# A change to a kernel

A Trainium2 kernel in raw Bass. Each change is traced through the code before it is run; then its result is given, and at the end why.

## The inputs

From the reference program:

~~~python
D_MODEL = 2048
BATCH = 1
SEQ = 256
DEPTH = 1
HEAD_DIM = 128
GRID_W = 64
Q_BLOCK = 128
EPS = 1e-6
A_HEADS = D_MODEL // (2 * HEAD_DIM)
A_KV_HEADS = A_HEADS // 4
A_GROUP = A_HEADS // A_KV_HEADS
A_ROPE_THETA = 10000.0
AXIAL_DIM = HEAD_DIM // 2
B_VDIM = 2 * HEAD_DIM
B_HEADS = D_MODEL // (2 * B_VDIM)
PARTIAL_ROPE_DIM = HEAD_DIM // 4
PARTIAL_ROPE_THETA = 500000.0
A_Q = A_HEADS * HEAD_DIM
A_KV = A_KV_HEADS * HEAD_DIM
B_QK = B_HEADS * 2 * HEAD_DIM
B_V = B_HEADS * B_VDIM
D_IN = A_Q + 2 * A_KV + 2 * B_QK + B_V
D_MIX = A_Q + B_V
D_FF = 5632
DEPTH_2 = 2
CTX_LEN = 256
POOL_WIDTH = D_MODEL // 4
CONV_WIDTH = D_MODEL // 4
NA_WIDTH = D_MODEL - POOL_WIDTH - CONV_WIDTH
MIX_WIDTH = POOL_WIDTH + NA_WIDTH + CONV_WIDTH
POOL_WINDOWS = (2, 4, 8, 16)
POOL_GROUP = POOL_WIDTH // len(POOL_WINDOWS)
NA_HEAD_DIM = 64
NA_HEADS = NA_WIDTH // NA_HEAD_DIM
NA_KH = 8
NA_KW = 16
ROPE_THETA = 10000.0
CONV_K = 31
NORM_EPS = 1e-6
LN_EPS = 1e-5
OFF_A_V = 0
def setup_inputs(seed=0):
    out = dict(first_inputs(seed))
    for name, value in second_inputs(seed + 1).items():
        if name != "x":
            out[name + "_2"] = value
    return out
def setup_inputs(seed=0):
    import zlib
    import numpy as np
    out = dict(_drawn_inputs(seed))
    spreads = {}
    factors = {'ffn1_norm': 5.081,
     'mix_norm': 3.025,
     'a_q_norm': 8.0,
     'a_k_norm': 8.0,
     'b_q_norm': 4.934,
     'b_k_norm': 4.578,
     'b_subln': 5.887,
     'ffn2_norm': 8.0,
     'out_norm': 2.875,
     'ctx_2': 2.794,
     'b_mod_2': 8.0,
     'norm_g_2': 8.0,
     'pool_scale_2': 4.243,
     'na_rpb_2': 24.703,
     'conv_dw_b_2': 57.762,
     'conv_ln_g_2': 42.021,
     'conv_ln_b_2': 64.0,
     'conv_pw_b_2': 60.247,
     'final_norm_g_2': 21.201}
    for name, (base, spread) in spreads.items():
        noise = np.random.default_rng([zlib.crc32(name.encode()), seed]).standard_normal(out[name].shape)
        drawn = base * np.exp(spread * noise) if base else spread * noise
        out[name] = __import__('jax').numpy.asarray(drawn.astype(out[name].dtype))
    for name, factor in factors.items():
        out[name] = (out[name] * factor).astype(out[name].dtype)
    return out
~~~

## The kernel

This version passes the check below. Parts that the changes do not touch are left out, as marked.

~~~python
from contextlib import ExitStack
import numpy as np
import concourse.bass as bass
from concourse import mybir
F32 = mybir.dt.float32
F32R = mybir.dt.float32r
ACT = mybir.ActivationFunctionType
ALU = mybir.AluOpType
AX = mybir.AxisListType.X
P = 128
D = 2048
KT = D // P
L = 256
CH = 512
# ... lines 15 to 18 left out
HD = 128
# ... lines 20 to 22 left out
NA_H, NA_D = 16, 64
GRID = 64
RPB_R, RPB_C = 15, 31
# ... lines 26 to 34 left out
def rope_tables():
    t = np.arange(L, dtype=np.float32)
    rows, cols = np.floor(t / GRID).astype(np.float32), (t % GRID).astype(np.float32)
# ... lines 38 to 41 left out
    def pair(dim):
        r, c = table(rows, dim, 10000.0), table(cols, dim, 10000.0)
        return [np.concatenate([r[k], c[k]], 1) for k in range(2)]
    a = pair(64)
    b = table(t, 32, 500000.0)
    n = [np.tile(m, (1, 2)) for m in pair(32)]
# ... lines 48 to 56 left out
def bias_rows(rpb):
    q, k = np.arange(GRID)[:, None], np.arange(GRID)[None, :]
    first = np.clip(q - 8, 0, GRID - 16)
    cols = np.clip(k - q + RPB_C // 2, 0, RPB_C - 1)
    rows = np.arange(6)[None, :] + 5 - np.arange(2)[:, None]
    b = rpb[:, :, rows[:, None, :, None], cols[None, :, None, :]]
# ... lines 63 to 67 left out
def build(nc, a, out, xs_dram):
    ctx = ExitStack()
    with ctx:
        sem_names = """raw0 raw1 raw2 raw3 hi_made lo_made pieces_used acc_done acc_taken tp_done tg_full tg_hi
            tg_lo ss_made var_made sd_made const_in rows_in cols_made cols_taken gate_act dve_step
# ... lines 73 to 79 stand in the diff
        base = (nc.sbuf_base + 63) // 64 * 64
        top = [base]
        def at(name, offset, shape, dt=F32):
            top[0] = max(top[0], base + offset + 4 * int(np.prod(shape[1:])))
            return nc.alloc_sbuf_tensor_at(name, shape, dt, offset=base + offset)
        K1 = 1024
# ... lines 86 to 88 left out
        H = 32 * K1
        Q = 96 * K1
        h1 = [at("h1_hi", H, [P, KT, L], F32R), at("h1_lo", H + 16 * K1, [P, KT, L], F32R)]
        x1 = at("x1", H + 48 * K1, [P, 2, D])
        zst = at("zst", H, [P, KT, 2 * L])
# ... lines 94 to 97 left out
        oT_hi = at("oT_hi", H + 32 * K1, [P, KT, L], F32R)
        oT_lo = [at(f"oT_lo{k}", Q + (20 + 8 * k) * K1, [P, KT // 2, L], F32R) for k in range(2)]
        cb = [at("cb0", Q + 96 * K1, [P, 2, KH]), at("cb1", H + 40 * K1, [P, 2, KH])]
        mw = at("mw", H + 32 * K1, [P, 2, KH])
# ... lines 102 to 118 left out
        hT = [at("hT_hi", H, [P, KT, 2 * L], F32R), at("hT_lo", H + 32 * K1, [P, KT, 2 * L], F32R)]
# ... lines 120 to 124 left out
        qkvg = at("qkvg", Q, [P, 4, 4, 2 * CH])
# ... lines 126 to 131 left out
        fgain = at("fgain", Q + 64 * K1, [P, D])
        yT = at("yT", Q + 64 * K1, [P, 4, 2, YW])
        cv = at("cv", Q + 73 * K1, [P, 4, 2 * L])
        ya = at("ya", Q + 83 * K1, [P, 4, CH])
# ... lines 136 to 142 stand in the diff
        rn = at("rn", H + 18 * K1, [P, 2, 2, P])
        zb = at("zb", H + 31 * K1, [P, 2, CH])
        sT = at("sT", H + 35 * K1, [P, 2, CH])
        cpw = at("cpw", H + 23 * K1, [P, 4, CH])
        cpb = at("cpb", H + 21 * K1, [P, CH])
        ball = at("ball", H + 39 * K1, [P, NA_H * 6 * GRID + L])
        bias = ball[:, 0:NA_H * 6 * GRID].rearrange("p (h n) -> p h n", n=6 * GRID)
        nil = ball[:, NA_H * 6 * GRID:]
# ... lines 151 to 188 left out
        acc = [ctx.enter_context(nc.psum_tensor(f"acc{i}", [P, CH], F32)) for i in range(4)]
        tp = [ctx.enter_context(nc.psum_tensor(f"tp{i}", [P, CH], F32)) for i in range(2)]
        cgw = ctx.enter_context(nc.psum_tensor("cgw", [P, 2, CH], F32))
        cg = [cgw[:, i, :] for i in range(2)]
# ... lines 193 to 216 left out
        for ly in range(2):
# ... lines 218 to 257 left out
        def wait(eng, name, value):
            if not isinstance(value, int) or value > 0:
                eng.wait_ge(S[name], value)
# ... lines 261 to 282 left out
        def hi_piece(act, g):
# ... lines 284 to 286 left out
            wait(act, "pieces_used", g + 1 - RING)
            act.activation(hi[:, g % RING, :], raw_piece(g), ACT.Copy).then_inc(S["hi_made"], 1)
# ... lines 289 to 298 left out
        def chunk_pieces(pe, src, nt, p0, kts, bank, free, after=None, before=None):
# ... lines 300 to 319 left out
        def bank_done(eng, ph, nt, c, t, kts=16):
# ... lines 321 to 338 left out
        def pair_cols(lap, u, off, width):
            first = lap * P + (u * P + off)
            return slice(first, first + width)
# ... lines 342 to 367 left out
        def _(sp):
            def unit(g, src):
                wait(sp, "lo_made", 4 * ((g - RING) // 2) + g % 2 + 3 if g >= RING else 0)
                sp.dma_start(raw[:, g % RING, :].rearrange("p (j n) -> p j n", j=2), src).then_inc(S[f"raw{g % RING}"], 16)
            def mod_load(n):
                wait(sp, "mod_done", n - 1)
                ly, m = divmod(n, MODS)
                cols = slice(m // 2 * P, (m // 2 + 1) * P)
# ... lines 376 to 414 left out
            for ly in range(2):
# ... lines 416 to 418 left out
                wait(sp, "acc_taken", phases[f"ca{ly}"].taken)
# ... lines 420 to 429 left out
                sp.dma_start(cpw[:], a["conv_pw_2"][ly].rearrange("(k p) n -> p k n", p=P)).then_inc(S["cf_in"], 16)
                sp.dma_start(cpb[:], row_bc(a["conv_pw_b_2"][ly:ly + 1, :], CH)).then_inc(S["cf_in"], 16)
# ... lines 432 to 444 left out
        def _(act):
# ... lines 446 to 474 left out
            def square(junk, src, dst):
                wait(act, "sq_made", squares[0])
# ... lines 477 to 503 left out
            def gate_up(ph, ly, extra):
                def u_hi(c, f):
                    act.wait_ge(S["tp_done"], ph.groups + 2 * c + f + 1)
                    act.activation(uT[0][:, 4 * c + 2 * f:4 * c + 2 * f + 2, :], tp[f][:].rearrange("p (k n) -> p k n", n=L),
                                   ACT.Copy).then_inc(S["tg_hi"], 1)
                for c in range(FC):
# ... lines 510 to 515 left out
                    wait(act, "tp_done", ph.groups + 2 * c)
                    for t in range(2):
                        gate_done(act, ph, c, 0, t)
                        act.activation(ub[:, t], acc[t][:], ACT.Silu, scale=rs[:, t:t + 1]).then_inc(S["gate_act"], 1)
# ... lines 520 to 558 left out
            def exps(q):
                act.wait_ge(S["m_ready"], q + 1)
                if 2 <= q < 10:
                    act.wait_ge(S["cg_done"], q - 1)
                elif q >= 12:
                    act.wait_ge(S["cg_done"], 9 + (q - 12) // 2)
# ... lines 565 to 571 left out
            def pt_copy(k):
                act.wait_ge(S["cg_done"], k + 1)
                if k >= 2:
                    act.wait_ge(S["o_done"], k - 1)
                act.activation(pt1[:, k % 2], tp[0][:].rearrange("p (k n) -> p k n", n=L),
                               ACT.Copy).then_inc(S["cg_taken"], 1)
            def head_hi(q):
                act.wait_ge(S["o_done"], q + 1)
                act.activation(oT_hi[:, q, :], tp[1][:, 0:L], ACT.Copy).then_inc(S["oh_hi"], 1)
            head_squares = [0]
            def head_square(pos, t, h):
                n = head_squares[0]
                wait(act, "hq_made", n - 7)
# ... lines 585 to 588 left out
            def at1_side(s):
# ... lines 590 to 604 left out
                for g in now(T_AT, s - 5):
                    act.wait_ge(S["tq_done"], g + 1)
                    c0 = TG[g][2]
                    act.activation(qkT[:, c0:c0 + 2, :], cg[TG[g][3]][:].rearrange("p (k n) -> p k n", n=L),
                                   ACT.Copy).then_inc(S["tq_taken"], 1)
# ... lines 610 to 620 left out
                for h in now((155, 156, 166, 167), s):
                    act.wait_ge(S["tp_done"], g0 + h + 1)
                    act.activation(oT_hi[:, 8 + 2 * h:10 + 2 * h, :], cg[h % 2][:].rearrange("p (k n) -> p k n", n=L),
                                   ACT.Copy).then_inc(S["tg_hi"], 1)
# ... lines 625 to 689 left out
            def ca0_side(c, j):
# ... lines 691 to 694 left out
                if j in (5, 7):
                    t = (5, 7).index(j)
                    act.wait_ge(S["rs_made"], 5)
                    act.activation(x4[:, t], x1[:, t], ACT.Copy, scale=zs[:, t:t + 1]).then_inc(S["x4_in"], 1)
# ... lines 699 to 713 left out
            cgs = 12
            for ly in range(2):
                nt = NT[ly]
                z_side = (ca0_side, ca1_side)[ly]
                def ca_side(c, j, ly=ly, nt=nt, z_side=z_side):
# ... lines 719 to 727 left out
                    if c == 3 and j in (2, 3, 8, 9):
# ... lines 729 to 732 left out
                        act.activation(yT[:, k, 0:nt // 2, PAD:PAD + L],
                                       tp[k % 2][:, 0:nt * P].rearrange("p (s n) -> p s n", n=L),
                                       ACT.Copy).then_inc(S["yt_taken"], 1)
                    if c == 3 and j in (11, 12, 15, 16):
                        g = (11, 12, 15, 16).index(j)
                        act.wait_ge(S["pl_done"], 4 * ly + g + 1)
                        act.activation(pdT[:, g, 0:nt * P], cg[g % 2][:, 0:nt * P], ACT.Copy).then_inc(S["pl_taken"], 1)
# ... lines 740 to 743 left out
                    if c == 0 and 5 <= j < 5 + nt:
                        act.wait_ge(S["acc_taken"], phases[f"ca{ly}"].taken + 5 * nt)
                        act.activation(gC[:, j - 5], ca[:, 2, j - 5], ACT.Silu).then_inc(S["gc_made"], 1)
                for k, (nm_, _, n_, _) in enumerate(SEGS[ly]):
# ... lines 748 to 763 stand in the diff
                    k = (4 if ly else 0) + t
                    act.wait_ge(S["cz_done"], k + 1)
                    if t >= 2:
                        act.wait_ge(S["pw_done"], k - 1)
                    for c in range(4):
                        ins = act.activation(sT[:, t % 2, c * P:(c + 1) * P], cg[t % 2][:, c * P:(c + 1) * P], ACT.Silu,
# ... lines 770 to 778 stand in the diff
                        act.activation(pr[:, u % 2], pr[:, u % 2], ACT.Exp, bias=nm[:, u % 2, 0:1], scale=-1.0,
                                       accum_out=sm[:, u % 2, 0:1]).then_inc(S["p_made"], 1)
                    else:
                        for t in range(2):
                            ins = act.activation(pr[:, u % 2, t * L:(t + 1) * L], acc[u % 2][:, t * L:(t + 1) * L],
# ... lines 784 to 786 left out
                def na_pt(lap, u):
                    act.wait_ge(S["pt_done"], lap * U + (u0 + u + 1))
                    act.wait_ge(S["o_done"], lap * U + (12 + max(u0 + u - 1, 0)))
# ... lines 790 to 803 stand in the diff
                na_laps(act, step, nt)
                units += 8 * U
                cgs += 16
                def o_hi(n, ly=ly, nt=nt):
                    ph = phases[f"mx{ly}"]
                    act.wait_ge(S["tp_done"], ph.turns + n + 1)
                    act.activation(hT[0][:, kt_of(n), 0:nt * P], o_bank(nt, n), ACT.Copy).then_inc(S["tg_hi"], 1)
                def o2_side(c, j, ly=ly, nt=nt):
                    if c == 0 and j < 16:
                        o_hi(j)
                    for i in gate_at(nt, c, j - 6):
                        who, k = strip_of(nt, i)
                        act.wait_ge(S["gs_done"], 8 * ly + i + 1)
                        act.activation(gatb[:, who, k * CH:(k + 1) * CH], cg[i % 2][:], ACT.Copy).then_inc(S["gs_taken"], 1)
# ... lines 818 to 840 left out
            act.activation(x4[:, 0], x4[:, 0], ACT.Copy, scale=zs[:, 0:1]).then_inc(S["y_made"], 1)
# ... lines 842 to 845 left out
        def _(dve):
            link = Link(dve, S["dve_step"])
# ... lines 848 to 852 left out
            def sum_squares(nt):
# ... lines 854 to 857 left out
                dve.tensor_scalar(rs[:, 0:nt], ss[:, 0:nt], 1.0 / D, EPS, ALU.mult, ALU.add).then_inc(S["var_made"], 1)
# ... lines 859 to 870 left out
            def modulation(ly, c):
# ... lines 872 to 878 left out
                dve.scalar_tensor_tensor(out=mA[:, c], in0=mA[:, c], scalar=1.0, in1=vec[:, (3 + ly) * KT:(4 + ly) * KT],
                                         op0=ALU.add, op1=ALU.mult).then_inc(S["mods_made"], 1)
# ... lines 881 to 888 left out
            def z_diag(a, n):
                dve.wait_ge(S["rs_made"], norms[0])
                dve.tensor_tensor(sdg[:, 0:n], ident[:].unsqueeze(1).broadcast_to([P, n, P]),
                                  zs[:, a:a + n].unsqueeze(2).broadcast_to([P, n, P]), ALU.mult).then_inc(S["s_diag"], 1)
            def z_full(ph, src, n, streams):
                f0 = ph.fulls + later(streams)
                wait(dve, "tg_lo", ph.groups - ph.fulls + f0 + n - 1)
                cols = slice(streams[0] * L, (streams[-1] + 1) * L)
                dve.tensor_tensor(tm2[:, n % 2, cols], src[:, kt_of(n), cols], cg[0][:, cols], ALU.mult)\
                   .then_inc(S["tg_full"], 1)
            def z_lo(ph, n, streams):
                kt = kt_of(n)
                dve.wait_ge(S["tg_hi"], ph.groups + later(streams) + n + 1)
                for who in streams:
                    cols = slice(who * L, (who + 1) * L)
# ... lines 904 to 907 left out
            def mod_part(n):
# ... lines 909 to 911 left out
                wait(dve, "mod_done", n)
# ... lines 913 to 918 left out
            def gate_up(ph, gates, ly, extra):
                def u_lo(c, f):
                    cols = slice(4 * c + 2 * f, 4 * c + 2 * f + 2)
# ... lines 922 to 939 left out
            def down_proj(ph, ly, after):
                for c in range(4):
# ... lines 942 to 947 left out
                    for t in range(2):
                        bank_done(dve, ph, 2, c, t, DK)
                        xv = x1[:, t, c * CH:(c + 1) * CH]
                        dve.scalar_tensor_tensor(out=xv, in0=acc[2 * (c % 2) + t][:], scalar=0.5, in1=xv, op0=ALU.mult,
                                                 op1=ALU.add).then_inc(S["acc_taken"], 1)
# ... lines 953 to 967 left out
            dve.tensor_copy(vec[:], acc[0][:, 0:NV]).then_inc(S["cols_taken"], 1)
# ... lines 969 to 1010 left out
            def axial_tables(k):
                g = gbc[:, k].rearrange("p (b s n) -> p b s n", b=2, s=2)
                dve.tensor_tensor(tA[:, k, 0], ropa[:, 0], both_tiles(gbc[:, k], HD), ALU.mult)
                for t in range(2):
                    dst, sn = (v.rearrange("p (b s n) -> p b s n", b=2, s=2) for v in (tA[:, k, 1, t], ropa[:, 1, t]))
# ... lines 1016 to 1027 left out
            def swapped(pos, t):
                nh, k, x = 4 if pos else 2, int(pos in (0, 3, 5)), qk_src(pos, t)
                for hf in range(2):
                    if pos < 3:
                        xv, rv = (v.rearrange("p (h b s n) -> p h b s n", b=2, s=2, n=32) for v in (x, rp2[:, 0:nh * HD]))
                        sn = tA[:, k, 1, t].rearrange("p (b s n) -> p b s n", b=2, s=2)[:, :, hf, :]
                        ins = dve.tensor_tensor(rv[:, :, :, hf, :], xv[:, :, :, 1 - hf, :],
                                                sn.unsqueeze(1).broadcast_to([P, nh, 2, 32]), ALU.mult)
                    else:
                        d0, d1 = 16 * hf, 16 * (1 - hf)
                        xv, rv = x.rearrange("p (h n) -> p h n", n=HD), rp2[:, 0:nh * 32].rearrange("p (h n) -> p h n", n=32)
# ... lines 1039 to 1041 left out
            def rotated(pos, t):
                nh, k, x = 4 if pos else 2, int(pos in (0, 3, 5)), qk_src(pos, t)
                xv = x.rearrange("p (h n) -> p h n", n=HD)
# ... lines 1045 to 1053 left out
            def k_scaled(pos, t):
                nh, c0 = (2, 0) if pos == 0 else (4, 4 * pos - 2)
                xv = qk_src(pos, t).rearrange("p (h n) -> p h n", n=HD)
# ... lines 1057 to 1179 left out
            def x_add(c, t):
                xv = x1[:, t, c * CH:(c + 1) * CH]
                dve.tensor_tensor(xv, acc[2 * (c % 2) + t][:], xv, ALU.add).then_inc(S["acc_taken"], 1)
# ... lines 1183 to 1205 left out
            def d2_side(c, j):
# ... lines 1207 to 1213 left out
                if c == 3 and j == 32:
                    z_sums(4, 6, 4)
                    dve.tensor_scalar(zv[:, 4:6], zv[:, 4:6], 1.0 / D, EPS, ALU.mult, ALU.add).then_inc(S["var_made"], 1)
# ... lines 1217 to 1225 left out
            dve.scalar_tensor_tensor(out=zv[:, 2:4], in0=zv[:, 0:2], scalar=EPS, in1=zv[:, 2:4], op0=ALU.mult,
                                     op1=ALU.add).then_inc(S["var_made"], 1)
# ... lines 1228 to 1264 left out
            for ly in range(2):
                nt = NT[ly]
                def ca_take(i, t, ly=ly):
                    if i == 0 and t == 0:
                        dve.wait_ge(S["xs_out"], 16 * (ly + 1))
                    dve.tensor_copy(ca[:, CA[i][1], t], acc[t][:]).then_inc(S["acc_taken"], 1)
                z_side = (ca0_side, ca1_side)[ly]
                def ca_side(c, j, ly=ly, nt=nt, z_side=z_side):
# ... lines 1273 to 1277 left out
                    if c == 3 and j in (4, 5, 6, 7):
                        k = 4 * ly + j - 4
                        dve.tensor_scalar(cv[:, j - 4], ones[:, 0:1].broadcast_to([P, 2 * L]), cvec[:, k:k + 1], None,
                                          ALU.mult).then_inc(S["conv_step"], 1)
                    if c == 4 and j in (9, 10, 14, 15)[:nt]:
# ... lines 1283 to 1287 left out
                        link(dve.tensor_tensor(ya[:, t], cg[t % 2][:], psc[:], ALU.mult))
# ... lines 1289 to 1292 left out
                for nm_, c0, n_, snt in SEGS[ly]:
                    def tap(i, s, c0=c0):
                        j = i + c0
                        dve.wait_ge(S["conv_step"], j * 16 + (132 * ly + s + 1))
                        c, kk = s % 4, s // 4
                        yv = yT[:, c, 0:ns_, bass.ds(j * 4 + kk, L)]
                        av = cv[:, c, 0:nt * P].rearrange("p (s n) -> p s n", n=L)
                        dve.scalar_tensor_tensor(out=av, in0=yv, scalar=dw[:, ly, bass.ds(j * 16 + s, 1)], in1=av,
                                                 op0=ALU.mult, op1=ALU.add).then_inc(S["conv_step"], 1)
                    def take4(i, t, c0=c0):
                        dve.tensor_copy(qkvg[:, c0 // 2, t, bass.ds(i * CH, CH)], acc[t][:]).then_inc(S["acc_taken"], 1)
                    stream(phases[f"s{ly}{nm_}"], n_, snt, take4, extra=tap)
                for t in range(nt):
                    dve.wait_ge(S["cf_done"], (4 if ly else 0) + t + 1)
                    link(dve.bn_stats(bn[:, t], acc[t][:]))
                for t in range(nt):
                    ins = dve.bn_aggr(mv[:, t], bn[:, t])
                link(ins)
                dve.tensor_scalar(sv[:, 0:nt], mv[:, 0:nt, 1], LN_EPS, None, ALU.add).then_inc(S["z_made"], 1)
                dve.wait_ge(S["cf_sd"], ly + 1)
                link(dve.reciprocal(sv[:, 0:nt], sv[:, 0:nt]))
                U = 6 if nt == 4 else 4
                u0, kinds = units, kinds_of(nt)
# ... lines 1316 to 1338 stand in the diff
                        e, t = kinds[u % U]
                        if u % U == 0:
                            dve.wait_ge(S["bias_in"], 64 * (ly + 1))
                            dve.wait_ge(S["nil_made"], ly + 1)
# ... lines 1343 to 1345 left out
                        dve.tensor_tensor_reduce(pr[:, u % 2].rearrange("p (s n) -> p s n", n=L),
                                                 acc[u % 2][:].rearrange("p (s n) -> p s n", n=L), both, -1.0, 3e38, ALU.add,
                                                 ALU.min, nm[:, u % 2, 0:1]).then_inc(S["m_ready"], 1)
                    else:
                        link(dve.tensor_reduce(mx[:, u % 2], acc[u % 2][:].rearrange("p (t n) -> p t n", n=L), AX,
                                               ALU.max))
                        dve.tensor_scalar(nm[:, u % 2], mx[:, u % 2], -1.0, None, ALU.mult).then_inc(S["m_ready"], 1)
                def na_sum(lap, u):
                    dve.wait_ge(S["p_made"], lap * U + (16 + u0 + u + 1))
                    dve.wait_ge(S["o_taken"], lap * U + (ot0 + u - 1))
                    link(dve.reciprocal(rr[:, u % 2], sm[:, u % 2]) if kinds[u % U][1] == 2 else
                         dve.reciprocal(rr[:, u % 2, 0:1], sm[:, u % 2, 0:1]))
                def na_out(lap, u):
                    e, t = kinds[u % U]
                    dve.wait_ge(S["o_done"], lap * U + (12 + u0 + u + 1))
                    for k, tt in enumerate((2, 3) if t == 2 else (t,)):
                        gv = qkvg[:, 3, tt, pair_cols(lap, u // U, e * NA_D, NA_D)]
                        ins = dve.scalar_tensor_tensor(out=gv, in0=acc[2 + u % 2][:, k * NA_D:(k + 1) * NA_D],
                                                       scalar=rr[:, u % 2, k:k + 1], in1=gv, op0=ALU.mult, op1=ALU.mult)
# ... lines 1365 to 1387 stand in the diff
                        cols = slice(k * L, (k + 1) * L)
                        ins = dve.tensor_tensor(r2[k], tp[t % 2][:, cols], cpb[:, cols], ALU.add)
                    link(ins)
                    for k in range(2):
                        cols = slice(k * L, (k + 1) * L)
                        ins = dve.tensor_tensor(gC[:, t, cols], r2[k], gC[:, t, cols], ALU.mult)
                    ins.then_inc(S["yc_made"], 1)
                for t in range(nt):
                    if t >= 2:
                        dve.wait_ge(S["cz_done"], (4 if ly else 0) + t - 1)
                    dve.tensor_scalar(zb[:, t % 2], acc[t][:], mv[:, t, 0:1], sv[:, t:t + 1], ALU.subtract,
# ... lines 1399 to 1410 stand in the diff
                na_max(0, 0)
                na_max(0, 1)
                na_laps(dve, step, nt)
                units += 8 * U
                def o_low(n, ly=ly, nt=nt):
                    dve.wait_ge(S["tg_hi"], phases[f"mx{ly}"].groups + n + 1)
                    cols = slice(0, nt * P)
                    dve.tensor_tensor(hT[1][:, kt_of(n), cols], o_bank(nt, n), hT[0][:, kt_of(n), cols].bitcast(F32),
# ... lines 1419 to 1421 left out
                def add_gated(i, t, ly=ly, nt=nt):
                    cols = bass.ds(i * CH, CH)
# ... lines 1424 to 1428 left out
                    dve.tensor_tensor(tm2[:, t % 2], acc[t][:], gatb[:, t // 2, cols], ALU.mult)\
# ... lines 1430 to 1432 left out
                    xv = x4[:, t, cols]
                    dve.tensor_tensor(xv, tm2[:, t % 2], xv, ALU.add).then_inc(S["acc_taken"], 1)
                def o2_side(c, j, ly=ly, nt=nt):
                    if c == 0 and j < 16:
                        o_low(j)
                    for i in gate_at(nt, c, j):
                        who, k = strip_of(nt, i)
                        wait(dve, "gs_done", 8 * ly + i - 1)
# ... lines 1441 to 1459 left out
                dve.tensor_scalar(zv[:, 0:2], zv[:, 0:2], 1.0 / D, EPS, ALU.mult, ALU.add).then_inc(S["var_made"], 1)
# ... lines 1461 to 1471 left out
            dve.tensor_scalar(zv[:, 0:2], zv[:, 0:2], 1.0 / D, EPS, ALU.mult, ALU.add).then_inc(S["var_made"], 1)
# ... lines 1473 to 1477 left out
        def _(pe):
# ... lines 1479 to 1482 left out
            def z_turn(src, t0, d0):
                for f in range(2):
                    z_turned[0] += 1
                    wait(pe, "zt_taken", z_turned[0] - 2)
                    for k in range(2):
                        for t in range(2):
                            cols = slice(d0 + (2 * f + k) * P, d0 + (2 * f + k + 1) * P)
# ... lines 1490 to 1495 left out
            def begin(ph):
                pe.wait_ge(S["tg_lo"], ph.groups)
                wait(pe, "acc_taken", ph.taken)
            def x_turn(ph, c, ready=None):
                if ready:
                    ready()
                for f in range(2):
                    wait(pe, "tg_lo", ph.groups + 2 * c + f - 1 if c else ph.groups)
# ... lines 1504 to 1510 left out
            def gate_up(ph, nph, gates, turn):
# ... lines 1512 to 1521 left out
                for c in range(FC):
                    p0 = ph.pieces + 32 * c
                    for j in range(32):
# ... lines 1525 to 1528 left out
                        for t in range(2):
                            if kt == 0 and c == 0:
                                wait(pe, "acc_taken", ph.taken - 3 + 2 * half + t)
# ... lines 1532 to 1555 left out
            def stream(ph, src, chunks, nt, before):
                for c in range(chunks):
                    chunk_pieces(pe, src, nt, ph.pieces + 16 * c, 16, acc,
                                 lambda t, c=c: wait(pe, "acc_taken", ph.taken + nt * (c - 1) + t + 1 if c else
                                                     ph.taken + min(t + 1 - before, 0)))
            def stream2(ph, src, chunks, after, ready=None):
                for c in range(chunks):
                    def free(t, c=c):
                        wait(pe, "acc_taken", ph.taken + 2 * (c - 2) + t + 1)
# ... lines 1565 to 1577 left out
            pe.transpose(acc[0][:, 0:NV], vrow[:], ident[0:NV, 0:NV]).then_inc(S["cols_made"], 1)
# ... lines 1579 to 1628 left out
            def turn_p(k, pv):
# ... lines 1630 to 1632 left out
                else:
                    pe.wait_ge(S["cg_taken"], k)
# ... lines 1635 to 1637 left out
                ins.then_inc(S["cg_done"], 1)
            def head_values(q):
                pe.wait_ge(S["cg_taken"], q + 1)
                wait(pe, "oh_lo", q)
# ... lines 1642 to 1645 left out
            def diff_values(h):
                pe.wait_ge(S["cg_taken"], 9 + h)
# ... lines 1648 to 1689 left out
            for c, kt0, n in O_PARTS:
# ... lines 1691 to 1694 left out
                for k in range(n):
                    kt = kt0 + kt_of(k)
                    pe.wait_ge(S["lo_made"], ph.pieces + i + 1)
                    for t in range(2):
                        if kt == 0:
                            pe.wait_ge(S["acc_taken"], ph.taken + (-1, -3, 1, 3)[c] + t)
                        tt = slice(t * P, (t + 1) * P)
# ... lines 1702 to 1741 left out
            units, cgs = 0, 12
            for ly in range(2):
                nt = NT[ly]
                def ca_side(c, j, ly=ly, nt=nt):
                    if ly:
                        ca1_side(c, j)
                    if (c, j) == (2, 13) or (c, j) == (3, 3):
                        c0 = 0 if c == 2 else 2
                        pe.wait_ge(S["glu_made"], 4 * ly + nt)
                        wait(pe, "zt_taken", z_turned[0])
# ... lines 1752 to 1770 left out
                    if c == 4 and j in (4, 5, 10, 11)[:nt]:
# ... lines 1772 to 1776 left out
                        for g in range(4):
                            ins = pe.matmul(cg[t % 2][:, g * P:(g + 1) * P], pdT[:, g, t * P:(t + 1) * P], wpool[:, g, :],
# ... lines 1779 to 1787 left out
                fill(cg[0], 4)
                pe.wait_ge(S["conv_step"], 132 * (ly + 1))
                pe.wait_ge(S["yt_taken"], 4 * (ly + 1))
                for t in range(nt):
                    pe.wait_ge(S["acc_taken"], phases[f"mx{ly}"].taken - nt + t + 1)
                    for c in range(4):
                        ins = pe.transpose(acc[t][:, c * P:(c + 1) * P], cv[:, c, t * P:(t + 1) * P], ident[:])
                    ins.then_inc(S["cf_done"], 1)
                def normed_turn(t):
                    pe.wait_ge(S["z_made"], (5 if ly else 0) + t + 2)
                    if t >= 2:
                        pe.wait_ge(S["s_made"], (4 if ly else 0) + t - 1)
                    for c in range(4):
                        ins = pe.transpose(cg[t % 2][:, c * P:(c + 1) * P], zb[:, t % 2, c * P:(c + 1) * P], ident[:])
                    ins.then_inc(S["cz_done"], 1)
                def pointwise(t):
                    k = (4 if ly else 0) + t
                    pe.wait_ge(S["s_made"], k + 1)
                    if t >= 2:
                        pe.wait_ge(S["yc_made"], k - 1)
                    for c in range(4):
                        ins = pe.matmul(tp[t % 2][:], sT[:, t % 2, c * P:(c + 1) * P], cpw[:, c, :], start=(c == 0),
                                        stop=(c == 3))
# ... lines 1811 to 1836 stand in the diff
                    for j in range(4):
                        src = pr[:, u % 2, j * P:(j + 1) * P] if kinds[u % U][1] < 2 else \
                            pr[:, u % 2, (j % 2) * L + j // 2 * P:(j % 2) * L + j // 2 * P + P]
                        ins = pe.transpose(tp[u % 2][:, j * P:(j + 1) * P], src, ident[:])
                    ins.then_inc(S["pt_done"], 1)
                def na_values(lap, u):
# ... lines 1843 to 1845 left out
                    for k in range(1 if t < 2 else 2):
                        js = range(4) if t < 2 else range(2)
                        for j in js:
                            lh = pt[:, u % 2, j * P:(j + 1) * P] if t < 2 else \
                                pt[:, u % 2, j * L + k * P:j * L + (k + 1) * P]
                            ins = pe.matmul(acc[2 + u % 2][:, k * NA_D:(k + 1) * NA_D], lh,
                                            qkvg[:, 2, j if t < 2 else 2 + j, pair_cols(lap, u // U, e * NA_D, NA_D)],
# ... lines 1853 to 1862 stand in the diff
                fill(cg[0], 6)
                normed_turn(0)
                for t in range(nt):
                    if t + 1 < nt:
                        normed_turn(t + 1)
                    if t == 0:
# ... lines 1869 to 1876 stand in the diff
                na_turn(0, 0)
                na_laps(pe, step, nt)
                units += 8 * U
                cgs += 16
                pe.wait_ge(S["pt_taken"], units)
                ring = 8 // nt
                def o_turn(n, ly=ly, nt=nt, ring=ring, units=units):
# ... lines 1884 to 1888 left out
                    for t in range(nt):
                        src = ya[:, t, kt * P:(kt + 1) * P] if kt < 4 else gC[:, t, (kt - 12) * P:(kt - 11) * P] \
                            if kt >= 12 else qkvg[:, 3, t, (kt - 4) * P:(kt - 3) * P]
# ... lines 1892 to 1895 left out
                def o2_side(c, j, ly=ly, nt=nt, ring=ring, o_turn=o_turn):
                    if c == 0 and j + ring < 16:
                        o_turn(j + ring)
                    for i in gate_at(nt, c, j - 1):
                        pe.wait_ge(S["gate_diag"], 8 * ly + i + 1)
                        wait(pe, "gs_taken", 8 * ly + i - 1)
                        pe.matmul(cg[i % 2][:], ones[:], dg[:, i % 2], start=True, stop=True).then_inc(S["gs_done"], 1)
# ... lines 1903 to 1924 left out
        def _(pool):
            def gain_load(c):
                wait(pool, "w_made", 2 * c)
# ... lines 1928 to 1950 left out
            for ly in range(2):
# ... lines 1952 to 1957 left out
                if ly == 1:
                    pool.wait_ge(S["conv_step"], 132)
                    pool.wait_ge(S["tg_full"], phases["n41"].fulls + 16 + 6)
# ... lines 1961 to 1967 stand in the diff
    return [(e, t) for e in range(2) for t in ((0, 1, 2) if nt == 4 else (0, 1))]
def kernel(**inputs):
    import concourse.bacc as bacc
# ... lines 1971 to 1977 left out
    arrays.update(cosa=cosa, sina=sina, cosb=cosb, sinb=sinb, cosn=cosn, sinn=sinn, pmat=pool_matrices(),
                  ident=np.eye(P, dtype=np.float32))
# ... lines 1980 to 1986 left out
~~~

## The check

Each version is built for the chip and then run in the instruction-level simulator with its race detector on. The run must end, and the outputs must be finite and agree with the reference within bounds. A version can fail by a data race, a semaphore race, a deadlock, NaN or inf, wrong values, a read of memory that it has not written, or a refusal by the build. The simulator fills memory that was never written with NaN and refuses most reads of bytes that still belong to an earlier tile.

## Change 1, to the kernel above

~~~diff
--- before.py
+++ after.py
@@ -73,7 +73,7 @@
              x_in0 x_in1 x_in2 x_in3 sq_made oh_hi oh_lo rope_in roped qk_ss qk_sd cg_done cg_taken s_done m_ready p_made pn_made
             o_done o_taken lam_e ob_made x4_in xs_out ctx_in c_raw modw0 modw1 mod_done silu_c
             ca_const_in glu_made gates_made yt_done yt_taken pl_done pl_taken py_done py_taken pad_made
-            conv_step cf_in cf_done z_made cz_done s_made pw_done yc_made na_in bias_in nil_made
+            conv_step cf_in cf_done z_made cz_done s_made pw_done yc_made na_in bias_in nil_made zero_made q1_taken rot_made
             st_dve st_act pt_done pt_taken gs_done gs_taken x4r_in fin_in y_out gate_diag rs_made cf_sd zt_done zt_taken w_made og_in s_diag sbc_done mods_made y1_made sig_made ag_made gc_made hq_made tq_done tq_taken
             tmp_made y_made""".split()
         S = {n: ctx.enter_context(nc.semaphore(n)) for n in sem_names}
@@ -136,7 +136,10 @@
         gC = at("gC", Q + 91 * K1, [P, 4, CH])
         dg = at("dg", Q + 83 * K1, [P, 2, CH])
         st = at("st", H, [P, 8, P])
-        T = at("T", H + 4 * K1, [P, 2 * CH])
+        Tq = [[at("Tq00", H + 4 * K1, [P, CH]), at("Tq01", Q + 81 * K1, [P, CH])],
+              [at("Tq10", H + 31 * K1, [P, CH]), at("Tq11", H + 33 * K1, [P, CH])]]
+        Tk = [at("Tk0", H + 6 * K1, [P, CH]), at("Tk1", H + 35 * K1, [P, CH])]
+        rot = at("rot", Q + 64 * K1, [P, 2, 2, 2, P])
         pr = at("pr", H + 8 * K1, [P, 2, CH])
         pt = at("pt", H + 12 * K1, [P, 2, CH])
         ropn = at("ropn", H + 16 * K1, [P, 2, 2, P])
@@ -748,16 +751,16 @@
                     stream(phases[f"s{ly}{nm_}"].pieces, n_, after=gate_c if k == 0 else None)
                 U = 6 if nt == 4 else 4
                 u0, kinds = units, kinds_of(nt)
-                def stage_ctx(lap, n):
-                    act.wait_ge(S["cg_done"], lap * 2 + (cgs + 2 * n))
-                    cols = pair_cols(lap, n, 0, P)
+                def stage_ctx(p):
+                    act.wait_ge(S["cg_done"], cgs + 2 * p)
+                    cols = slice(p * P, (p + 1) * P)
                     ins = act.activation(st[:, 4:6], qkvg[:, 1, 2:4, cols], ACT.Copy)
                     if nt == 4:
                         ins = act.activation(st[:, 6:8], qkvg[:, 0, 2:4, cols], ACT.Copy)
                     ins.then_inc(S["st_act"], 1)
                 act.wait_ge(S["acc_taken"], phases[f"mx{ly}"].taken)
                 act.activation(qkvg[:, 3, 0:nt], qkvg[:, 3, 0:nt], ACT.Silu).then_inc(S["gates_made"], 1)
-                stage_ctx(0, 0)
+                stage_ctx(0)
                 act.wait_ge(S["z_made"], (5 if ly else 0) + 1)
                 act.activation(sv[:, 0:nt], sv[:, 0:nt], ACT.Sqrt).then_inc(S["cf_sd"], 1)
                 for t in range(nt):
@@ -770,9 +773,11 @@
                                              scale=cvec[:, 8 + 4 * ly + c:9 + 4 * ly + c],
                                              bias=cvec[:, 16 + 4 * ly + c:17 + 4 * ly + c])
                     ins.then_inc(S["s_made"], 1)
-                def take_k(lap, n):
-                    act.wait_ge(S["cg_done"], lap * 2 + (cgs + 2 * n + 2))
-                    act.activation(T[:, CH:2 * CH], cg[1][:], ACT.Copy).then_inc(S["cg_taken"], 1)
+                def take_k(p):
+                    act.wait_ge(S["cg_done"], cgs + 2 * p + 2)
+                    if p == 1:
+                        act.wait_ge(S["pw_done"], (4 if ly else 0) + nt)
+                    act.activation(Tk[p % 2][:], cg[1][:], ACT.Copy).then_inc(S["cg_taken"], 1)
                 def na_exp(lap, u):
                     act.wait_ge(S["m_ready"], lap * U + (16 + u0 + u + 1))
                     if kinds[u % U][1] < 2:
@@ -790,14 +795,14 @@
                     act.activation(pt[:, u % 2], tp[u % 2][:], ACT.Copy).then_inc(S["pt_taken"], 1)
                 def step(lap, k, end):
                     if k == 1 and end > U:
-                        stage_ctx(lap, 1)
+                        stage_ctx(lap + 1)
+                    if k == U - 2 and end > U:
+                        take_k(lap + 1)
                     if k + 1 < end:
                         na_exp(lap, k + 1)
-                    if k == U - 2 and end > U:
-                        take_k(lap, 1)
                     if k < end:
                         na_pt(lap, k)
-                take_k(0, 0)
+                take_k(0)
                 na_exp(0, 0)
                 na_exp(0, 1)
                 na_pt(0, 0)
@@ -1316,23 +1321,31 @@
                 ot0 = B_HEADS + u0
                 dve.wait_ge(S["acc_taken"], phases[f"mx{ly}"].taken)
                 cg0 = 12 + 16 * ly
-                def rope(lap, n, s):
-                    if s == 0:
-                        dve.wait_ge(S["cg_done"], lap * 2 + (cg0 + 2 * n))
-                    xv = qkvg[:, s, 0:2, pair_cols(lap, n, 0, P)]
-                    link(dve.tensor_tensor(rn[:, 0], xv, ropn[:, 0], ALU.mult))
-                    xh, rh, sh = (v.rearrange("p t (b h n) -> p t b h n", h=2, n=16) for v in (xv, rn[:, 1], ropn[:, 1]))
-                    for hf in range(2):
-                        link(dve.tensor_tensor(rh[:, :, :, hf, :], xh[:, :, :, 1 - hf, :], sh[:, :, :, hf, :], ALU.mult))
-                    ins = dve.tensor_tensor(st[:, 2 * s:2 * s + 2], rn[:, 0], rn[:, 1], ALU.add)
-                    if s == 0:
-                        link(ins)
+                def rope(p, r):
+                    xv = qkvg[:, 0:2, 0:2, p * P:(p + 1) * P]
+                    cv_, sn = (ropn[:, i].unsqueeze(1).broadcast_to([P, 2, 2, P]) for i in range(2))
+                    if r == 0:
+                        wait(dve, "st_dve", 8 * ly + p)
+                        dve.tensor_tensor(rot[:, 0], xv, cv_, ALU.mult).then_inc(S["rot_made"], 1)
+                    elif r < 3:
+                        hf = r - 1
+                        xh, sh = (v.rearrange("p s t (b h n) -> p s t b h n", h=2, n=16) for v in (xv, rot[:, 1]))
+                        sn_h = ropn[:, 1].rearrange("p t (b h n) -> p t b h n", h=2, n=16)
+                        for i in range(2):
+                            ins = dve.tensor_tensor(sh[:, i, :, :, hf, :], xh[:, i, :, :, 1 - hf, :], sn_h[:, :, :, hf, :],
+                                                    ALU.mult)
+                        ins.then_inc(S["rot_made"], 1)
                     else:
-                        ins.then_inc(S["st_dve"], 1)
-                def take_q(lap, n):
-                    dve.wait_ge(S["cg_done"], lap * 2 + (cg0 + 2 * n + 1))
-                    dve.tensor_scalar(T[:, 0:nt * P], cg[0][:, 0:nt * P], NA_D ** -0.5, None,
+                        dve.wait_ge(S["rot_made"], 3 * (8 * ly + p + 1))
+                        dve.wait_ge(S["cg_done"], cg0 + 2 * p)
+                        dve.tensor_tensor(st[:, 0:4].rearrange("p (s t) n -> p s t n", s=2), rot[:, 0], rot[:, 1],
+                                          ALU.add).then_inc(S["st_dve"], 1)
+                def take_q(p):
+                    dve.wait_ge(S["cg_done"], cg0 + 2 * p + 1)
+                    dve.tensor_scalar(Tq[p % 2][0][0:NA_D, 0:nt * P], cg[0][0:NA_D, 0:nt * P], NA_D ** -0.5, None,
                                       ALU.mult).then_inc(S["cg_taken"], 1)
+                    dve.tensor_scalar(Tq[p % 2][1][NA_D:P, 0:nt * P], cg[0][NA_D:P, 0:nt * P], NA_D ** -0.5, None,
+                                      ALU.mult).then_inc(S["q1_taken"], 1)
                 def na_max(lap, u):
                     dve.wait_ge(S["s_done"], lap * U + (16 + u0 + u + 1))
                     if kinds[u % U][1] < 2:
@@ -1365,23 +1378,22 @@
                     ins.then_inc(S["o_taken"], 1)
                 def step(lap, k, end):
                     na_sum(lap, k - 1)
-                    if k == 1 and end > U:
-                        rope(lap, 1, 0)
+                    if k == U - 2 and end > U:
+                        take_q(lap + 1)
                     if k + 1 < end:
                         na_max(lap, k + 1)
-                    if k == U - 2 and end > U:
-                        take_q(lap, 1)
+                    if lap == 0 and k == 1:
+                        rope(1, 3)
+                    if lap < 6:
+                        for r in ((0,) if k == U - 3 else (1, 2) if k == U - 1 else (3,) if k == U else ()):
+                            rope(lap + 2, r)
                     na_out(lap, k - 1)
-                    if k == 1 and end > U:
-                        rope(lap, 1, 1)
                 dve.wait_ge(S["gc_made"], 4 * ly + nt)
                 def conv_gate(t):
                     if t == 0:
                         dve.wait_ge(S["cf_in"], 32 * (ly + 1))
                     dve.wait_ge(S["pw_done"], (4 if ly else 0) + t + 1)
-                    if t == 0:
-                        dve.wait_ge(S["st_dve"], 8 * ly + 1)
-                    else:
+                    if t:
                         dve.wait_ge(S["yc_made"], (4 if ly else 0) + t)
                     r2 = rn[:, 0].rearrange("p t n -> p (t n)"), rn[:, 1].rearrange("p t n -> p (t n)")
                     for k in range(2):
@@ -1399,12 +1411,14 @@
                                       ALU.mult).then_inc(S["z_made"], 1)
                     if t == 1:
                         dve.wait_ge(S["na_in"], 32 * (ly + 1))
-                        rope(0, 0, 0)
-                        rope(0, 0, 1)
+                        for r in range(4):
+                            rope(0, r)
                     if t >= 2:
                         conv_gate(t - 2)
                 conv_gate(nt - 2)
-                take_q(0, 0)
+                take_q(0)
+                for r in range(3):
+                    rope(1, r)
                 conv_gate(nt - 1)
                 dve.wait_ge(S["yc_made"], (4 if ly else 0) + nt)
                 dve.wait_ge(S["gates_made"], ly + 1)
@@ -1811,26 +1825,32 @@
                     ins.then_inc(S["pw_done"], 1)
                 U = 6 if nt == 4 else 4
                 u0, kinds = units, kinds_of(nt)
-                def staged(lap, n):
-                    pe.wait_ge(S["st_dve"], lap + (8 * ly + n + 1))
-                    pe.wait_ge(S["st_act"], lap + (8 * ly + n + 1))
-                    pe.wait_ge(S["cg_taken"], lap * 2 + (cgs + 2 * n))
+                def staged(p):
+                    pe.wait_ge(S["st_dve"], 8 * ly + p + 1)
+                    pe.wait_ge(S["st_act"], 8 * ly + p + 1)
+                    pe.wait_ge(S["cg_taken"], cgs + 2 * p)
+                    wait(pe, "q1_taken", 8 * ly + p)
                     for m, tiles in enumerate(((0, 1, 6, 7)[:nt], (2, 3, 4, 5))):
                         for k, tt in enumerate(tiles):
                             ins = pe.transpose(cg[m][:, k * P:(k + 1) * P], st[:, tt], ident[:])
                         ins.then_inc(S["cg_done"], 1)
                 def na_scores(lap, u):
                     e, t = kinds[u % U]
-                    r = slice(e * NA_D, (e + 1) * NA_D)
+                    pair = lap + u // U
+                    q, kk = Tq[pair % 2][e], Tk[pair % 2]
+                    if u % U == U // 2:
+                        pe.wait_ge(S["q1_taken"], 8 * ly + pair + 1)
                     if u % U == 0:
+                        if pair == 1:
+                            pe.wait_ge(S["zero_made"], 4 * ly + 4)
                         pe.wait_ge(S["cg_taken"], lap * 2 + (cgs + 2 * (u // U) + 2))
                     pe.wait_ge(S["p_made"], lap * U + (16 + u0 + u - 1))
                     if t < 2:
-                        ins = pe.matmul(acc[u % 2][:], T[r, t * P:(t + 1) * P], T[r, CH:2 * CH], start=True, stop=True)
+                        ins = pe.matmul(acc[u % 2][:], q[:, t * P:(t + 1) * P], kk[:], start=True, stop=True)
                     else:
                         for tt in range(2):
-                            ins = pe.matmul(acc[u % 2][:, tt * L:(tt + 1) * L], T[r, L + tt * P:L + (tt + 1) * P],
-                                            T[r, CH + L:2 * CH], start=True, stop=True)
+                            ins = pe.matmul(acc[u % 2][:, tt * L:(tt + 1) * L], q[:, L + tt * P:L + (tt + 1) * P],
+                                            kk[:, L:2 * L], start=True, stop=True)
                     ins.then_inc(S["s_done"], 1)
                 def na_turn(lap, u):
                     pe.wait_ge(S["p_made"], lap * U + (16 + u0 + u + 1))
@@ -1853,10 +1873,10 @@
                                             start=(j == 0), stop=(j == js[-1]))
                     ins.then_inc(S["o_done"], 1)
                 def step(lap, k, end):
+                    if k == U - 2 and end > U:
+                        staged(lap + 1)
                     if k + 1 < end:
                         na_scores(lap, k + 1)
-                    if k == U - 2 and end > U:
-                        staged(lap, 1)
                     if k < end:
                         na_turn(lap, k)
                     na_values(lap, k - 1)
@@ -1869,8 +1889,9 @@
                         pe.wait_ge(S["cf_in"], 32 * (ly + 1))
                     if t == nt - 1:
                         pe.wait_ge(S["s_made"], (4 if ly else 0) + nt)
-                        staged(0, 0)
+                        staged(0)
                     pointwise(t)
+                pe.wait_ge(S["zero_made"], 4 * ly + 2)
                 na_scores(0, 0)
                 na_scores(0, 1)
                 pe.wait_ge(S["yc_made"], (4 if ly else 0) + nt)
@@ -1961,7 +1982,13 @@
                 pool.memset(yT[:, :, :, 0:PAD], 0.0).then_inc(S["pad_made"], 1)
                 pool.memset(yT[:, :, :, PAD + L:YW], 0.0).then_inc(S["pad_made"], 1)
                 pool.wait_ge(S["na_in"], 32 * (ly + 1))
-                pool.memset(nil, 0.0).then_inc(S["nil_made"], 1)
+                for n in range(2):
+                    if n:
+                        pool.wait_ge(S["cz_done"], 4 if ly == 0 else 6)
+                    pool.memset(Tq[n][0][NA_D:P, :], 0.0).then_inc(S["zero_made"], 1)
+                    pool.memset(Tq[n][1][0:NA_D, :], 0.0).then_inc(S["zero_made"], 1)
+                    if n == 0:
+                        pool.memset(nil, 0.0).then_inc(S["nil_made"], 1)
             pool.wait_ge(S["tg_lo"], phases["o21"].groups)
             pool.dma_start(fgain[:], row_bc(a["final_norm_g_2"], D)).then_inc(S["fin_in"], 16)
 def kinds_of(nt):
~~~

### Trace

1. Hunks in order.
- Semaphores: adds `zero_made`, `q1_taken`, `rot_made`.
- SBUF: `T` becomes `Tq00` (H+4K), `Tq01` (Q+81K), `Tq10` (H+31K), `Tq11` (H+33K), `Tk0` (H+6K), `Tk1` (H+35K), 2 KiB each; `rot` at Q+64K, 4 KiB.
- ACT `stage_ctx(p)`: single pair index; call follows.
- ACT `take_k(p)`: writes `Tk[p % 2]`, `pw_done` wait for p = 1; moved before `na_exp`.
- DVE `rope(p, r)`: four stages through `rot` into `st[:, 0:4]`; `take_q` splits into two partition halves, incrementing `cg_taken` and `q1_taken`.
- DVE `step`: `take_q` before `na_max`, rope stages spread out; `conv_gate` loses its `st_dve` wait.
- DVE prologue: `rope(0, 0..3)`, `rope(1, 0..2)`.
- PE `staged(p)` gains a `q1_taken` wait; `na_scores` contracts over 128 partitions of `Tq`, `Tk`.
- PE `step`: `staged` before `na_scores`; `zero_made` wait before the first scores.
- Pool: four memsets of `Tq` halves.

2. Loop form. `na_laps` is left out. The new tests `lap == 0`, `lap < 6`, `if pair == 1` and `Tq[pair % 2]` need a Python integer `lap`, while `wait` allows for non-integers. The printed lines do not settle this. `na_max(0, 0)`, `na_max(0, 1)` precede the laps, so k runs 1..U, and `units += 8 * U` gives pairs 0..7.

3. Overlaps. Q = H+64K. `Tq10`, `Tq11` cover `zb` (H+31K..35K). `Tk1` covers `sT[:, 0]`. `rot` covers `yT` (Q+64K up to `cv` at Q+73K). `Tq01` fills Q+81K..83K, between `cv` (8 KiB) and `ya`. `Tq00`, `Tk0` reuse the bytes of `T`.

4. `rot` against `yT`. The taps read `yT` on DVE and increment `conv_step`. PE waits `conv_step >= 132 * (ly + 1)` before `cf_done`, and DVE waits `cf_done` before `bn_stats`, ahead of `rope(0, 0)`. Closed by that chain. The layer-1 pad memsets follow pool waits on `conv_step` 132 and `tg_full` of `n41`, a phase after the layer-0 laps.

5. `Tk1` against `sT`. `pointwise` reads `sT[:, t % 2]`; `take_k(1)` waits `pw_done >= 4` (ly 0, nt 4) or `6` (ly 1, nt 2), all pointwise matmuls of the layer.

6. `Tq1x` against `zb`. Pool waits `cz_done` 4 or 6, which are the totals, so every transpose of `zb` is complete. `take_q(1)` waits `cg_done >= cg0 + 3`, from `staged(1)`, issued on PE long after `normed_turn`; the Trainium skill (TensorE: Matmul & The Clock Gate) states matmuls complete in program order. Pool writes partitions 64..127 of `Tq10`, DVE 0..63: disjoint. In layer 1 `zb` clobbers the zeros and the pool rewrites them. `zero_made` counts 2, 4, 6, 8, matching `4 * ly + 2` and `4 * ly + 4`.

7. `zero_made` as a semaphore. Wait value 2 is met only by two pool increments, both issued before the `cz_done` wait, but the n = 1 increments could in principle be counted too. Each memset completes when all eight cores finish, and each core works its instructions in order, so the third cannot finish before the first two. No ambiguity follows.

8. Rope counts. `rot_made` gains 3 per pair; r = 3 waits `3 * (8 * ly + p + 1)`. For U = 6: r0 at k = 3, r1 and r2 at k = 5, r3 at k = 6. For U = 4: k = 1, 3, 4. In lap 0, k = 1, U = 4, `rope(1, 3)` precedes `rope(2, 0)`, which waits `st_dve >= 8 * ly + 2`, given by `rope(1, 3)`. Laps 0..5 cover pairs 2..7, so `st_dve` reaches 8 per layer. r1 and r2 write `rot[:, 1]` without a wait of their own, but are issued after r0's wait on the previous reader. Dims: `sh[:, i, :, :, hf, :]` has three free dims [2, 4, 16], `xv` three [2, 2, 128].

9. Cycle test. `rope(lap + 2, 3)` at k = U waits `cg_done >= cg0 + 2 * lap + 4`, from `staged(lap + 1)` at PE k = U-2. That needs `st_dve >= 8 * ly + lap + 2` (previous lap, or lap 0 k = 1), `st_act` from ACT k = 1, `cg_taken` and `q1_taken` from `take_q(lap)`, `take_k(lap)`. DVE `take_q(lap + 1)` at k = U-2 follows `na_sum(lap, U-3)`, needing `p_made` from ACT step U-4 or, for U = 4, from the previous lap's step k = U or the prologue. PE reaches `staged` after `na_values(lap, U-4)`, whose printed producers lie in earlier steps. ACT `take_k` at k = U-2 blocks what follows it on ACT, `na_exp` and `na_pt` included. No cycle appears.

10. `cg_taken` ambiguity. It has two incrementers, ACT and DVE. `staged(p)` waits `cgs + 2 * p`, and no pair-p increments can exist before `staged(p)` itself runs. `na_scores` waits `cgs + 2 * pair + 2`: `staged(pair + 1)` is issued later on PE, so exactly both pair increments are counted. `cg[0]` reuse is covered by `q1_taken >= 8 * ly + p`, since the second read of `take_q` ends there.

11. PSUM banks. `take_q` reads `cg[0]` after `cg_done` +1 while PE writes `cg[1]`; each `cg[i]` is 512 fp32, one bank apiece. `fill(cg[0], ...)` runs before `normed_turn(0)`. After the laps, `o2_side` writes `cg` behind scores that waited on `q1_taken` of pair 7.

12. WAR on `Tq`, `Tk`. `take_q(lap + 1)` overwrites the buffers of pair lap-1. Its last `na_scores` precede `staged(lap + 1)` on PE, and `cg_done` from those transposes orders them. e = 1 starts at u % U = U // 2 (3 of 6, 2 of 4), where the `q1_taken` wait stands. For nt = 2 only q columns 0..255 are read, and these are written.

13. Values. Zero rows times finite `Tk` rows add nothing; `Tk` is fully written from `cg[1]`, four transposes.

14. Removed `st_dve` wait in `conv_gate(0)`. It guarded `rn` against rope; rope now uses `rot`. `st` writes by `rope(0, 3)` wait `cg_done >= cg0`, as before. `qkvg[:, 0:2]` is only read, `na_out` writes `qkvg[:, 3]`.

15. First memsets of `Tq00`, `Tq01`. They follow `na_in >= 32 * (ly + 1)`. H+4K lies in `hT_hi`, read by PE streams; `ropn` at H+16K lies in the same tensor and its load signals `na_in`, so that load must already follow those reads. The SP lines are left out. Earlier users of Q+81K..83K are also left out; among printed tensors that range is free. In layer 1, `na_in` 64 again follows the streams, which come after the layer-0 laps.

16. Weighing. No fault is certain from the printed lines. The riskiest new accesses are `Tk1` over `sT`, closed by `act.wait_ge(S["pw_done"], (4 if ly else 0) + nt)`, and the `Tq1x` memsets over `zb`, closed by the `cz_done` wait. Open risks are the unseen form of `na_laps` (a build refusal) and an unseen occupant of Q+81K (a race). The forecast is a pass.

Verdict before the run: it passes the check (chance of passing: 60 in 100).

### Result

The version failed with a data race.

~~~text
RaceCondition: Serialization hazard (Pool instruction with Q7 core 0 writing SBUF partitions 64-79 then Pool instruction with Q7 core 4 writing SBUF partitions 64-79): the earlier instruction is Pool instruction #29 and engine Pool is only synchronized with Pool instructions through #28 when the current instruction issues; two Q7 cores both reading, or both writing, the same 16 SBUF partitions at the same time can corrupt data and hang the Pool engine (seen on trn2 hardware). Make the Pool engine wait for the earlier instruction's completion before it issues the current one.
Earlier instruction:
I-33912 :  PL Memset wait:S[na_in]>=32 out=[dt.float32@Tq00_106_set+32768:[[512, 64], [1, 512]]] mode=Const constant=0  update:S[zero_made]++1
Current instruction:
I-33914 :  PL Memset out=[dt.float32@ball_121_set+6144:[[6400, 128], [1, 256]]] mode=Const constant=0  update:S[nil_made]++1
~~~

## Trying a fix

The message names two Pool memsets with no completion wait between them. The earlier, #29, zeroes `Tq[0][0][NA_D:P, :]`. Cores are counted from the operand's start partition, 64, so core 0 writes 64-79. The current one zeroes `nil` on 128 partitions, so core 4 writes 64-79. Pool is synchronized only through #28. The change set this off by placing the half memsets before `nil`. The same slip stands between `nil` and `Tq[1][0][NA_D:P, :]`: `cz_done` comes from transposes that need no `nil`. A repair must separate `nil` from every upper-half memset. With `nil` first and a wait for `nil_made`, one wait serves both places: the four half memsets pair cores 0-3 only with 64-127 or with 0-63, never two cores with one block.

~~~diff
--- before.py
+++ after.py
@@ -1983,4 +1983,6 @@
                 pool.memset(yT[:, :, :, PAD + L:YW], 0.0).then_inc(S["pad_made"], 1)
                 pool.wait_ge(S["na_in"], 32 * (ly + 1))
+                pool.memset(nil, 0.0).then_inc(S["nil_made"], 1)
+                pool.wait_ge(S["nil_made"], ly + 1)
                 for n in range(2):
                     if n:
@@ -1988,6 +1990,4 @@
                     pool.memset(Tq[n][0][NA_D:P, :], 0.0).then_inc(S["zero_made"], 1)
                     pool.memset(Tq[n][1][0:NA_D, :], 0.0).then_inc(S["zero_made"], 1)
-                    if n == 0:
-                        pool.memset(nil, 0.0).then_inc(S["nil_made"], 1)
             pool.wait_ge(S["tg_lo"], phases["o21"].groups)
             pool.dma_start(fgain[:], row_bc(a["final_norm_g_2"], D)).then_inc(S["fin_in"], 16)
~~~

`nil_made` rises once per layer, so `ly + 1` waits for exactly the memset just issued and cannot deadlock. All upper-half memsets then start after core 4 has finished with `nil`. The `zero_made` totals stay 2 and 4 per layer. The remaining risk is a fault that the run had not reached: the reuse of `zb` and `sT`, the overlap of `rot` with `yT`, or the pad memsets of layer 1. The printed waits appear to order these, so a pass is more likely. Chance of passing: 76 in 100.

The patched version passed the check.

The run confirms that `nil` first, with a wait for `nil_made`, clears the reported race and that no other fault shows; the patched version was not run on a chip. The patch cures the fault and keeps the whole change. It gives up the overlap of `nil` with the half memsets. The pair of `nil` and `Tq[1][0][NA_D:P, :]`, which the same wait orders, was not tested alone.

## Why change 1 failed

Two Q7 cores must not both write, or both read, the same 16 SBUF partitions at once, even where the bytes differ. That rule comes from the message, which reports corruption and hangs seen on trn2. The Trainium skill (GPSIMD Engine Reference) agrees that consecutive Pool instructions are no barrier between cores.

In the passing kernel, `nil` followed the `yT` pad memsets. Both start at partition 0, so each block kept the same core.

The trace in hindsight. No step compared the new Pool memsets with their neighbours on Pool. Step 7 came closest: "each core works its instructions in order". It used this only to clear the `zero_made` count. It did not ask whether order within one core also covers a `[NA_D:P]` memset followed by the full-height `nil` memset. Step 15 tested the first memsets only against other users of the same bytes.

The printed pool hunk shows memsets starting at partition 64, then 0, then `nil` over all 128, with no Pool wait on its own increments. The change of start partition over shared partitions was visible there.

The forecast of a pass in step 16, and the verdict, were wrong. So was its sentence that no fault is certain from the printed lines. Its choice of the riskiest accesses was wrong too: it named `Tk1` over `sT` and the `Tq1x` memsets over `zb`, and left out the `Tq00` half memset ahead of `nil`. The code behind its open risks, `na_laps` and Q+81K, is unchanged in the patched version, so the check found no fault in either.

To carry over. When a change adds or moves a Pool compute instruction, list the start partition and the range of its operands and of those of the Pool instructions before and after it, not only the nearest ones. Where two Q7 cores would both read or both write the same 16 partitions, look for a wait on Pool that puts the later instruction after the earlier one's completion, directly or through other engines, even if the bytes differ.
